# A change to a kernel

A Trainium2 kernel in raw Bass. Each change is traced through the code before it is run; then its result is given, and at the end why.

## The inputs

From the reference program:

~~~python
D_MODEL = 1024
BATCH = 1
SEQ = 256
DEPTH = 1
HEAD_DIM = 64
ATT_WIDTH = D_MODEL // 2
RWKV_WIDTH = D_MODEL - ATT_WIDTH
ATT_HEADS = ATT_WIDTH // HEAD_DIM
RWKV_HEADS = RWKV_WIDTH // HEAD_DIM
MIX_WIDTH = ATT_WIDTH + RWKV_WIDTH
DILATED_PATTERNS = ((128, 1), (512, 4), (2048, 16))
DECAY_LORA = 64
AAA_LORA = 64
GATE_LORA = 128
SHIFT_WIDTH = 3 * RWKV_WIDTH + DECAY_LORA + AAA_LORA + GATE_LORA
IN_WIDTH = 3 * ATT_WIDTH + SHIFT_WIDTH
PEER_N_KEYS = 128
PEER_N_EXPERTS = PEER_N_KEYS * PEER_N_KEYS
PEER_HEADS = 8
PEER_KEY_DIM = 256
PEER_TOPK = 16
PEER_TOKEN_BLOCK = 128
NORM_EPS = 1e-6
LNX_EPS = 64e-5
MASK_VALUE = -1e30
DEPTH_2 = 2
ROPE_THETA = 10000.0
GM_HEADS = D_MODEL // 2 // HEAD_DIM
GM_CHUNK = 128
NSA_HEADS = D_MODEL // 2 // HEAD_DIM
NSA_KV = NSA_HEADS // 4
NSA_HPG = NSA_HEADS // NSA_KV
CMP_LEN = 32
CMP_STRIDE = 16
SEL_BLOCK = 64
SEL_TOPN = 8
WINDOW = 512
Q_BLOCK = 128
POOL_WIDTH = D_MODEL // 2
POOL_WINDOWS = (2, 4, 8, 16)
S5_GROUP_CH = 16
def setup_inputs(seed=0):
    out = dict(first_inputs(seed))
    for name, value in second_inputs(seed + 1).items():
        if name != "x":
            out[name + "_2"] = value
    return out
def setup_inputs(seed=0):
    import zlib
    import numpy as np
    out = dict(_drawn_inputs(seed))
    spreads = {}
    factors = {'norm1_g': 2.911,
     'q_norm_g': 8.0,
     'k_norm_g': 8.0,
     'w_decay_up': 5.082,
     'k_k': 3.239,
     'lnx_g': 5.521,
     'lnx_b': 31.437,
     'norm2_g': 7.29}
    for name, (base, spread) in spreads.items():
        noise = np.random.default_rng([zlib.crc32(name.encode()), seed]).standard_normal(out[name].shape)
        drawn = base * np.exp(spread * noise) if base else spread * noise
        out[name] = __import__('jax').numpy.asarray(drawn.astype(out[name].dtype))
    for name, factor in factors.items():
        out[name] = (out[name] * factor).astype(out[name].dtype)
    return out
~~~

## The kernel

This version passes the check below. Parts that the changes do not touch are left out, as marked.

~~~python
from contextlib import ExitStack, contextmanager
import numpy as np
import concourse.bass as bass
from concourse import mybir
F32 = mybir.dt.float32
F32R = mybir.dt.float32r
U32 = mybir.dt.uint32
ACT = mybir.ActivationFunctionType
ALU = mybir.AluOpType
AXX = mybir.AxisListType.X
P = 128
S = 256
TT = S // P
D = 1024
KT = D // P
HD = 64
NH = 8
RING = 6
# ... lines 19 to 23 left out
TOPK = 16
SLOTS = NH * TOPK
NEG = -1e30
NC_CMP = (S - 32) // 16 + 1
S5T = 16
NORM_EPS = 1e-6
T_ADA, T_IN_TOK, T_IN, T_OUT, T_QUERY = 16, 4, 22, 8, 16
ADA_LATE, LATE_RING = 32, 6
# ... lines 32 to 36 left out
for _name, _n in (("c", 8), ("ada_b", 48), ("norm1_g", 8), ("mu_prev", 14), ("mu_next", 14), ("w_decay0", 8), ("a_gate0", 8),
                  ("k_k", 4), ("k_a", 4), ("r_k", 4), ("lnx_g", 4), ("lnx_b", 4), ("norm2_g", 8), ("q_norm_g", 1),
                  ("k_norm_g", 1), ("norm_w", 48), ("final", 8), ("pool_scale", 4), ("s5_d", 4), ("lam_re", S5T),
                  ("lam_im", S5T), ("log_dt", S5T)):
    VEC[_name] = (_at, _at + _n)
    _at += _n
NVEC = _at
MATS = ["ident", "ones", "blockones", "rotate"]
for _d in range(2):
    MATS += [f"strict{_d}", f"upto{_d}"]
# ... lines 47 to 52 stand in the diff
    a, b = t[:, None], t[None, :]
    out = np.zeros((len(MATS), P, P), np.float32)
# ... lines 55 to 60 stand in the diff
        rot[(m + half, m) if m % HD < half else (m - half, m)] = -1 if m % HD < half else 1
    out[MAT["rotate"]] = rot
    i, j = np.arange(P)[:, None] % HALF, np.arange(HALF)[None, :]
    for d in range(2):
        later = (b > a) if d == 0 else (b < a)
        out[MAT[f"strict{d}"]] = later
        out[MAT[f"upto{d}"]] = later | (a == b)
        mine = slice(d * HALF, (d + 1) * HALF)
        after = (j > i) if d == 0 else (j < i)
        out[MAT["half_ident"]][:, mine] = i == j
        out[MAT["half_strict"]][:, mine] = after
        for n in (1,) + LEVELS:
            out[MAT[f"half_level{n}"]][:, mine] = after & (i // (2 * n) == j // (2 * n)) & (i // n != j // n)
        out[MAT["half_row"]][:, mine] = (~after) & (i // 2 == j // 2) & (i != j)
    return out
class counter:
    def __init__(self):
        self.now = 0
    def __call__(self):
        self.now += 1
        return self.now
    def one(self):
        self.now += 1
        return 1
# ... lines 85 to 92 left out
def build(nc, A):
    with ExitStack() as ctx:
        def sb(name, shape, dt=F32, where=ctx):
            return where.enter_context(nc.sbuf_tensor(name, shape, dt))
# ... lines 97 to 100 left out
        hT = sb("hT", [P, KT, S])
# ... lines 102 to 104 left out
        mix = sb("mix", [P, KT, S])
        sq = sb("sq", [P, KT, S])
# ... lines 107 to 109 left out
        mod = sb("mod", [P, 48])
        gs = sb("gs", [P, 2, KT])
        ps = ctx.enter_context(nc.psum_tensor("ps", [P, 8, 512], F32))
# ... lines 113 to 116 left out
        table_in = sem("table_in")
        stored = sem("stored")
        tables = counter()
        sets = [[sem(f"stage{j}_{i}") for i in range(42)] for j in range(2)]
        stages = [0]
        stream = [0]
        def vec(name, i=0):
            return vecs[:, VEC[name][0] + i:VEC[name][0] + i + 1]
        def vec_all(name):
            return vecs[:, VEC[name][0]:VEC[name][1]]
        def mat(name):
            return mats[:, MAT[name], :]
        @contextmanager
        def stage():
            mine, other = sets[stages[0] % 2], sets[1 - stages[0] % 2]
            again = stages[0] > 0
            stages[0] += 1
            with nc.Block() as block:
                if again:
                    @block.gpsimd
                    def _(pool):
                        pool.sem_clear(range(other[0].num, other[0].num + len(other)))
                yield block, mine
# ... lines 140 to 161 left out
        def product(out, tile, k, source, start, stop, turns=0, token_major=False, src=None):
            n = split_no(tile) % PAIRS
            cols = slice(k * S, (k + 1) * S) if token_major else slice(k * P, (k + 1) * P)
# ... lines 165 to 170 left out
        def product_both(out, tile, k, source, start, stop):
            n = split_no(tile) % PAIRS
            cols = slice(k * P, (k + 1) * P)
# ... lines 174 to 198 left out
                        last = nc.tensor.matmul(ps[:, 0, 0:S], mat("ones"), sq[:, k, :], start=(k == 0),
                                                stop=(k == KT - 1))
# ... lines 201 to 217 left out
        def mean_square(pe, squared, summed, bank=7):
            for k in range(KT):
                pe.wait_ge(squared, k + 1)
                last = nc.tensor.matmul(ps[:, bank, 0:S], mat("ones"), sq[:, k, :], start=(k == 0), stop=(k == KT - 1))
            last.then_inc(summed, 1)
        def take_rstd(dve, summed, scaled, root, inverted, bank=7):
            dve.wait_ge(summed, 1)
            nc.vector.tensor_scalar(rstd[:, :], ps[:, bank, 0:S], 1.0 / D, NORM_EPS, ALU.mult, ALU.add
                                    ).then_inc(scaled, 1)
            dve.wait_ge(root, 1)
            nc.vector.reciprocal(rstd[:, :], rstd[:, :]).then_inc(inverted, 1)
            dve.wait_ge(inverted, 1)
        cs = sb("cs", [P, KT])
        with ExitStack() as tmp, stage() as (block, (c_ready, columns, v, squared, summed, scaled, root, inverted, vecs_in,
# ... lines 232 to 235 left out
            def _(sp):
                for i in range(RING):
                    sp.dma_start(ring[:, i, :], A["stream"][i]).then_inc(loaded[i], 16)
                sp.dma_start(xT[:, :, :], A["xT"].rearrange("(k p) t -> p k t", p=P)).then_inc(x_in, 16)
                refill(sp, first, T_ADA)
            @block.scalar
            def _(act):
                act.dma_start(vecs[:, :], A["vecs"]).then_inc(vecs_in, 16)
                act.dma_start(mats[:, :, :], A["mats"].rearrange("m p n -> p m n")).then_inc(mats_in, 16)
                act.wait_ge(vecs_in, 16)
                nc.scalar.activation(cs[:, :], vec_all("c"), ACT.Silu).then_inc(c_ready, 1)
                act.wait_ge(x_in, 16)
                for k in range(KT):
                    nc.scalar.activation(sq[:, k, :], xT[:, k, :], ACT.Square).then_inc(squared, 1)
                act.wait_ge(scaled, 1)
                nc.scalar.activation(rstd[:, :], rstd[:, :], ACT.Sqrt).then_inc(root, 1)
# ... lines 252 to 254 left out
            def _(dve):
                dve.wait_ge(c_ready, 1)
                for i in range(T_ADA):
                    total, k, slot = acc[:, i // KT, :], i % KT, i % RING
                    if i == T_ADA - 3:
                        dve.wait_ge(summed, 1)
                        nc.vector.tensor_scalar(rstd[:, :], ps[:, 7, 0:S], 1.0 / D, NORM_EPS, ALU.mult, ALU.add
                                                ).then_inc(scaled, 1)
# ... lines 263 to 270 left out
                dve.wait_ge(root, 1)
                nc.vector.reciprocal(rstd[:, :], rstd[:, :]).then_inc(inverted, 1)
                low(dve, T_ADA)
                dve.wait_ge(columns, 1)
                nc.vector.tensor_tensor(mod[:, 0:T_ADA], ps[:, 0, 0:T_ADA], vec_all("ada_b")[:, 0:T_ADA], ALU.add
                                        ).then_inc(v, 1)
# ... lines 277 to 280 left out
            def _(pe):
                def column(u):
                    pe.wait_ge(tiles_freed, KT * (u + 1))
                    for j in range(KT):
                        last = nc.tensor.matmul(ps[:, 0, u * KT + j:u * KT + j + 1], acc[:, u, j * P:(j + 1) * P],
                                                mat("ones")[:, 0:1], start=True, stop=True)
                    return last
                pe.wait_ge(mats_in, 16)
                mean_square(pe, squared, summed)
                column(0)
                column(1).then_inc(columns, 1)
        late_in = [sem(f"late_in{i}") for i in range(LATE_RING)]
        late_used = sem("late_used")
        def late_load(sp, i):
            if i >= LATE_RING:
                sp.wait_ge(late_used, i - LATE_RING + 1)
# ... lines 297 to 303 stand in the diff
            else:
                dve.wait_ge(late_used, i)
# ... lines 306 to 319 stand in the diff
                low_part = sb(f"low_part{first}", [P, 2, S], where=tmp)
                whole = None if copies else sb(f"whole{first}", [P, 2, S], where=tmp)
                total = tok_count + count
                splits = min(total, TOTAL - AHEAD - first)
                def bank(i):
                    return i - tok_count + tok_count // 2
                @block.sync
                def _(sp):
                    if loads:
                        loads(sp)
# ... lines 330 to 339 stand in the diff
                        for k in range(KT):
                            act.wait_ge(normed, k + 1)
                            if keep:
                                nc.scalar.activation(srch[:, k, :], src[:, k, :], ACT.Copy).then_inc(src_high, 1)
                            else:
                                nc.scalar.activation(srch[:, k, :], src[:, k, :], ACT.Identity, bias=norm[1](k)
                                                     ).then_inc(src_high, 1)
                    else:
                        split_high(act, src, gain, src_high)
                    if gain:
                        for k in range(KT):
                            nc.scalar.activation(sq[:, k, :], src[:, k, :], ACT.Square).then_inc(squared, 1)
                        high(act, first + AHEAD)
                        act.wait_ge(scaled, 1)
                        nc.scalar.activation(rstd[:, :], rstd[:, :], ACT.Sqrt).then_inc(root, 1)
                    elif not tok_count:
                        high(act, first + AHEAD)
                    def square(k):
                        act.wait_ge(written, k + 1)
                        nc.scalar.activation(sq[:, k, :], xT[:, k, :], ACT.Square).then_inc(squared, 1)
                    def copy_low(i, turns=0):
                        act.wait_ge(tiles_used, turns * RING + (split_no(first + i) + 1))
                        b = bank(i) % 2
                        nc.scalar.activation(low_part[:, b, :], ps[:, b, S:2 * S], ACT.Copy).then_inc(low_copied, 1)
# ... lines 364 to 383 left out
                    if stats:
                        square(count - 2)
                        square(count - 1)
                        act.wait_ge(scaled, 1)
                        nc.scalar.activation(rstd[:, :], rstd[:, :], ACT.Sqrt).then_inc(root, 1)
                @block.tensor
                def _(pe):
                    for i in range(tok_count):
# ... lines 392 to 394 left out
                        for k in range(KT // 2):
# ... lines 396 to 398 left out
                            for t in range(TT):
                                begins, ends = i % 2 == 0 and k == 0, i % 2 == 1 and k == KT // 2 - 1
                                cols = slice(t * P, (t + 1) * P)
# ... lines 402 to 498 left out
        def one(tensor, i):
            return tensor[:, bass.ds(i, 1), :].rearrange("p a t -> p (a t)")
        def swiglu(gain, aside=None, stats=False):
            with ExitStack() as tmp, stage() as (block, (src_high, src_low, squared, summed, scaled, root, inverted,
# ... lines 503 to 604 left out
                def _(dve):
# ... lines 606 to 632 left out
                    for b in range(4):
                        pair = xT[:, 2 * b:2 * b + 2, :].rearrange("p a t -> p (a t)")
# ... lines 635 to 638 left out
        def attention(pairs, out, tag, late_of=None):
# ... lines 640 to 654 left out
            with ExitStack() as tmp, stage() as (block, (scored, shifted, maxed, exped, probs_ready, turned, turned_back,
# ... lines 656 to 719 left out
                def _(dve):
                    n = counter()
                    def shift(p):
                        u = pairs[p]
                        W = sum(u["w"])
                        b = p % 2 * 2
                        own = sc[:, p % DEEP, :, 0:W]
                        dve.wait_ge(scored, p + 1)
                        if p >= DEEP:
                            dve.wait_ge(turned, 2 * (p - DEEP) + 2)
                        nc.vector.scalar_tensor_tensor(own, ps[:, b:b + 2, 0:W], HD ** -0.5, u["bias"], ALU.mult, ALU.add
                                                       ).then_inc(shifted, 1)
                        dve.wait_ge(shifted, p + 1)
                        if u["w"][0] == u["w"][1]:
                            nc.vector.tensor_reduce(stat[:, p, 0], own.rearrange("p x (t n) -> p x t n", t=TT), AXX, ALU.max,
                                                    negate=True).then_inc(maxed, 2)
                        else:
                            for t in range(TT):
                                nc.vector.tensor_reduce(stat[:, p, 0, :, t], own[:, :, columns(u, t)], AXX, ALU.max,
                                                        negate=True).then_inc(maxed, 1)
                        if small[p]:
                            dve.wait_ge(maxed, 2 * p + 2)
                            each = own.rearrange("p x (t n) -> p x t n", t=TT)
                            nc.vector.tensor_tensor(each, each, stat[:, p, 0].unsqueeze(3).broadcast_to(
                                [P, 2, TT, u["w"][0]]), ALU.add).then_inc(lowered, 1)
                    def settle():
                        dve.wait_ge(v, n.now)
                    def weigh(p):
                        u = pairs[p]
                        own = sc[:, p % DEEP, :, 0:sum(u["w"])]
                        dve.wait_ge(exped, exps_until(p))
                        if small[p]:
                            nc.vector.tensor_reduce(stat[:, p, 1], own.rearrange("p x (t n) -> p x t n", t=TT), AXX, ALU.add
                                                    ).then_inc(v, n.one())
                            settle()
                        nc.vector.reciprocal(stat[:, p, 2], stat[:, p, 1]).then_inc(v, n.one())
                        settle()
                        if u.get("gate") is not None:
                            nc.vector.tensor_tensor(stat[:, p, 2], stat[:, p, 2], u["gate"], ALU.mult).then_inc(v, n.one())
                            settle()
                        if u["w"][0] == u["w"][1]:
                            each = own.rearrange("p x (t n) -> p x t n", t=TT)
                            nc.vector.tensor_tensor(each, each, stat[:, p, 2].unsqueeze(3).broadcast_to(
                                [P, 2, TT, u["w"][0]]), ALU.mult).then_inc(probs_ready, 1)
                        else:
                            for t in range(TT):
                                part = own[:, :, columns(u, t)]
                                nc.vector.tensor_tensor(part, part, stat[:, p, 2, :, t:t + 1].broadcast_to(
                                    [P, 2, u["w"][t]]), ALU.mult).then_inc(*((probs_ready, 1) if t else (v, n.one())))
                            settle()
# ... lines 770 to 775 left out
                def _(act):
                    def exp(p):
                        u = pairs[p]
                        if small[p]:
                            act.wait_ge(lowered, sum(small[0:p + 1]))
                            own = sc[:, p % DEEP, :, 0:sum(u["w"])]
                            nc.scalar.activation(own, own, ACT.Exp).then_inc(exped, 1)
                            return
                        act.wait_ge(maxed, 2 * p + 2)
                        for x in range(2):
                            for t in range(TT):
                                own = sc[:, p % DEEP, x, columns(u, t)]
                                nc.scalar.activation(own, own, ACT.Exp, bias=stat[:, p, 0, x, t:t + 1],
                                                     accum_out=stat[:, p, 1, x, t:t + 1]).then_inc(exped, 1)
# ... lines 790 to 802 left out
                    for step in range(NP + 4):
                        if step < NP:
                            exp(step)
# ... lines 806 to 808 left out
                            copy_out(ends.index(step - 4))
        mixer = ExitStack()
        zT = sb("zT", [P, T_IN, S], where=mixer)
        vtok = sb("vtok", [P, TT, 512], where=mixer)
        wkv = ExitStack()
        alpha, beta, kappa, rho = (sb(n, [P, 2, 4, S], where=wkv) for n in ("alpha", "beta", "kappa", "rho"))
        gT = sb("gT", [P, 4, S], where=wkv)
# ... lines 816 to 906 stand in the diff
        feat = ExitStack()
        lora = sb("lora", [P, 2, 512], where=feat)
        g_up = sb("g_up", [P, 512], where=feat)
        logw = sb("logw", [P, 2, 4, S], where=feat)
# ... lines 911 to 922 stand in the diff
                nc.scalar.activation(zT[0:64, 20, :], zT[0:64, 20, :], ACT.Tanh).then_inc(squashed, 1)
                nc.scalar.activation(zT[:, 21, :], zT[:, 21, :], ACT.Sigmoid).then_inc(squashed, 1)
                for d in range(2):
                    act.wait_ge(raised, 8 * d + 8)
                    for j in range(4):
                        bank, col = 4 * d + j // 2, j % 2 * S
                        nc.scalar.activation(logw[:, d, j, :], ps[:, bank, col:col + S], ACT.Sigmoid,
                                             bias=vec("w_decay0", 4 * d + j)).then_inc(sig_done, 1)
                        nc.scalar.activation(aa[:, d, j, :], ps[:, bank + 2, col:col + S], ACT.Sigmoid,
                                             bias=vec("a_gate0", 4 * d + j)).then_inc(sig_done, 1)
            @block.tensor
            def _(pe):
                pe.wait_ge(ups_in, 32)
                pe.wait_ge(squashed, 2)
                for d in range(2):
                    for j in range(4):
                        bank, col = 4 * d + j // 2, j % 2 * S
                        nc.tensor.matmul(ps[:, bank, col:col + S], lora[0:64, d, j * P:(j + 1) * P], zT[0:64, 20, :],
# ... lines 941 to 946 stand in the diff
                    nc.vector.tensor_scalar(kk[:, j, :], kT[:, j, :], vec("k_k", j), None, ALU.mult).then_inc(v, 1)
# ... lines 948 to 1010 stand in the diff
                                          ).then_inc(v, n.one())
                    dve.wait_ge(v, n.now)
                    nc.vector.tensor_tensor(chunks, chunks, mid[:, d, :].unsqueeze(2).broadcast_to([P, 8, P]),
                                            ALU.subtract).then_inc(v, n.one())
                    dve.wait_ge(v, n.now)
                    pair = (cum[:, d], logw[:, d]) if d == 0 else (logw[:, d], cum[:, d])
                    nc.vector.tensor_tensor(off[:, d], pair[0], pair[1], ALU.subtract).then_inc(exp_in, 1)
                    dve.wait_ge(exp_in, d + 1)
# ... lines 1019 to 1068 stand in the diff
        bk_tok = sb("bk_tok", [P, 2, 2, 512], where=solve)
        with stage() as (block, (turned, *_)):
            jobs = [(v_tok[:, c, :], vT, c) for c in range(2)]
            jobs += [(bk_tok[:, d, i, :], (beta, kappa)[i][:, d], d) for d in range(2) for i in range(2)]
            @block.tensor
            def _(pe):
                for n, (_, src, c) in enumerate(jobs):
                    for j in range(4):
                        last = nc.tensor.transpose(ps[:, n, j * P:(j + 1) * P], src[:, j, c * P:(c + 1) * P],
                                                   mat("ident"))
# ... lines 1079 to 1109 left out
        def rows(h):
# ... lines 1111 to 1113 left out
        for first_chunk in (True, False):
            chunk = [0, 1] if first_chunk else [1, 0]
            cols = [slice(c * P, c * P + P) for c in chunk]
            with stage() as (block, (lt_done, x0_done, extra_done, w, *each)):
# ... lines 1118 to 1125 left out
                def _(pe):
# ... lines 1127 to 1155 left out
                    for d in range(2):
# ... lines 1157 to 1161 left out
                        for h in range(NH):
                            for b in range(2):
                                mine = slice(chunk[d] * P + b * HALF, chunk[d] * P + (b + 1) * HALF)
# ... lines 1165 to 1270 left out
                def _(dve):
# ... lines 1272 to 1319 left out
                    for d in range(2):
                        dve.wait_ge(y_ready[d], 1)
                        mine = ysum[:, chunk[d], :].rearrange("p (j q e) -> p q j e", q=2, e=HD)
# ... lines 1323 to 1386 left out
        project(T_OUT, mix, add_gated(16), stats=True)
# ... lines 1388 to 1401 left out
        with ExitStack() as tmp, stage() as (block, (counted, exp_in, exped, gates_done, dotted, gelued, weighed,
# ... lines 1403 to 1408 left out
            row = sb("row", [P, ROWS, 2 * D], where=tmp)
# ... lines 1410 to 1514 left out
            def _(act):
                def gate_exp(head):
                    t, cols = head // NH, slice(head % NH * TOPK, (head % NH + 1) * TOPK)
# ... lines 1518 to 1726 left out
        swiglu(norm_w(0, 0), stats=True)
# ... lines 1728 to 2201 left out
        swiglu(norm_w(1, 2), stats=True)
# ... lines 2203 to 2305 left out
    half = HD // 2
    inv = np.float32(10000.0) ** (-np.arange(half, dtype=np.float32) / half)
# ... lines 2308 to 2323 left out
~~~

## The check

Each version is built for the chip and then run in the instruction-level simulator with its race detector on. The run must end, and the outputs must be finite and agree with the reference within bounds. A version can fail by a data race, a semaphore race, a deadlock, NaN or inf, wrong values, a read of memory that it has not written, or a refusal by the build. The simulator fills memory that was never written with NaN and refuses most reads of bytes that still belong to an earlier tile.

## Change 1, to the kernel above

~~~diff
--- before.py
+++ after.py
@@ -47,6 +47,8 @@
 HALF = P // 2
 LEVELS = (2, 4, 8, 16, 32)
 MATS += ["half_ident", "half_strict", "half_row"] + [f"half_level{b}" for b in (1,) + LEVELS]
+MATS += ["pick", "spread0", "spread1"]
+QUARTER = P // 4
 MAT = {n: i for i, n in enumerate(MATS)}
 def constant_matrices():
     t = np.arange(P)
@@ -55,6 +57,12 @@
     out[MAT["ident"]] = a == b
     out[MAT["ones"]] = 1
     out[MAT["blockones"]] = a // HD == b // HD
+    for x in range(2):
+        mine = slice(x * HD, (x + 1) * HD)
+        for pair in range(2):
+            out[MAT["pick"]][mine, pair * QUARTER + 2 * pair + x] = 1
+            out[MAT[f"spread{pair}"]][2 * pair + x::QUARTER, mine] = 1
+        out[MAT["pick"]][t // QUARTER % 2 == x, 2 * QUARTER + x] = 1
     half = HD // 2
     rot = np.zeros((P, P), np.float32)
     for m in range(P):
@@ -297,7 +305,7 @@
             sp.dma_start(late_slot(i), A["ada_late"][i]).then_inc(late_in[i % LATE_RING], 16)
         def late_add(dve, i):
             k, slot = i % KT, i % LATE_RING
-            total = late_sum(i // KT)
+            total = late_sum
             dve.wait_ge(late_in[slot], 16 * (i // LATE_RING + 1))
             if k == 0:
                 last = nc.vector.tensor_scalar(total, late_slot(i), cs[:, k:k + 1], None, ALU.mult)
@@ -306,14 +314,38 @@
                 last = nc.vector.scalar_tensor_tensor(total, late_slot(i), cs[:, k:k + 1], total, ALU.mult,
                                                       ALU.add)
             last.then_inc(late_used, 1)
-        def late_column(pe, u):
-            pe.wait_ge(late_used, KT * (u + 1))
+        def quarter_rows(q):
+            return slice(q * QUARTER, (q + 1) * QUARTER)
+        def late_column(pe):
+            pe.wait_ge(late_used, KT)
             for j in range(KT):
-                last = nc.tensor.matmul(ps[:, 7, u * KT + j:u * KT + j + 1], late_sum(u)[:, j * P:(j + 1) * P],
-                                        mat("ones")[:, 0:1], start=True, stop=True)
+                last = nc.tensor.matmul(ps[:, 7, j:j + 1], late_sum[:, j * P:(j + 1) * P], mat("ones")[:, 0:1],
+                                        start=True, stop=True)
             return last
+        c_wide = mix[:, 7, :].rearrange("p (k m) -> p k m", m=QUARTER)
+        def late_rows(pe, pair, bank):
+            for n in range(2):
+                i = 2 * pair + n
+                pe.wait_ge(late_in[i % LATE_RING], 16 * (i // LATE_RING + 1))
+                for half in range(2):
+                    at = (2 * n + half) * QUARTER
+                    last = nc.tensor.matmul(ps[at:at + QUARTER, bank, :], c_wide[:, i % KT, :],
+                                            late_slot(i)[:, half * 512:(half + 1) * 512], start=(pair % 4 == 0),
+                                            stop=(pair % 4 == 3))
+            last.then_inc(late_used, 2)
+        def late_turn(u, rows):
+            for c in range(4):
+                at = 8 * u + 2 * c
+                last = nc.tensor.matmul(ps[:, 7, at:at + 2], rows[:, c * P:(c + 1) * P],
+                                        mat("pick")[:, 2 * QUARTER:2 * QUARTER + 2], start=True, stop=True)
+            return last
+        def late_mod(u):
+            cols = slice(16 + 8 * u, 24 + 8 * u)
+            return nc.vector.tensor_tensor(mod[:, cols].rearrange("p (h c) -> p h c", h=2),
+                                           ps[:, 7, 8 * u:8 * u + 8].rearrange("p (c h) -> p h c", h=2),
+                                           vec_all("ada_b")[:, cols].rearrange("p (h c) -> p h c", h=2), ALU.add)
         def project(count, src, evacuate, tok_count=0, tok_evacuate=None, gain=None, copies=False, norm=None, keep=False,
-                    stats=False, late_count=0, loads=None):
+                    stats=False, late_count=0, loads=None, last_loads=None):
             with ExitStack() as tmp, stage() as (block, (bank_free, src_high, src_low, squared, summed, scaled, root,
                                                          inverted, low_copied, normed, shifting, written, *_)):
                 first = take(tok_count + count)
@@ -330,10 +362,12 @@
                     if late_count:
                         for i in range(total):
                             refill(sp, first + i, 1)
-                            if i < late_count:
+                            if i < late_count + LATE_RING:
                                 late_load(sp, i)
                     else:
                         refill(sp, first, total)
+                    if last_loads:
+                        last_loads(sp)
                 @block.scalar
                 def _(act):
                     if norm:
@@ -816,91 +850,132 @@
         bonus = sb("bonus", [P, 4, S], where=wkv)
         ysum = sb("ysum", [P, 2, 512], where=wkv)
         carry = sb("carry", [P, 2, 4], where=wkv)
-        LATE_W_IN = 20
+        LATE_W_IN, LATE_PREP = KT, 3 * KT
         def late_slot(i):
             slot = i % LATE_RING
             return (alpha, beta, kappa)[slot // 2][:, slot % 2].rearrange("p a t -> p (a t)")
-        def late_sum(u):
-            return (hT[:, 0:4, :], hT[:, 4:8, :], mix[:, 4:8, :], ysum[:, :, :])[u].rearrange("p a t -> p (a t)")
+        late_sum = hT[:, 0:4, :].rearrange("p a t -> p (a t)")
+        attn = ExitStack()
+        bias = sb("bias", [P, NH, TT, S], where=attn)
+        def load_bias(sp):
+            for h in range(NH):
+                sp.dma_start(bias[:, h, :, :], A["attn_bias"][h].rearrange("(t p) k -> p t k", p=P)
+                             ).then_inc(table_in, 16)
         def copy_in(i, high_part, low_part):
             return nc.vector.tensor_tensor(one(zT, i), high_part, low_part, ALU.add)
         project(T_IN, hT, copy_in, T_IN_TOK,
                 lambda i, src: nc.vector.tensor_copy(vtok[:, :, i * S:(i + 1) * S], src), copies=True,
-                norm=(lambda k: gs[:, 0, k:k + 1], lambda k: mod[:, k:k + 1]), late_count=LATE_W_IN)
-        attn = ExitStack()
-        bias = sb("bias", [P, NH, TT, S], where=attn)
-        with ExitStack() as tmp, stage() as (block, (squared, summed, scaled, root, v, c0_ready, weighted, before_in,
-                                                     both_in, late_summed, *_)):
-            root_qk = rho[:, :, :, :].rearrange("p d a t -> p (d a t)")
+                norm=(lambda k: gs[:, 0, k:k + 1], lambda k: mod[:, k:k + 1]), late_count=LATE_W_IN,
+                last_loads=load_bias)
+        with ExitStack() as tmp, stage() as (block, (squared, summed, scaled, root, inverted, spread, c0_ready, c_ready,
+                                                     weighted, before_in, both_in, late_summed, late_copied,
+                                                     late_turned, *_)):
+            root_qk = gT[:, 0, :]
             c0 = sb("c0", [P, 14], where=tmp)
-            shiftd = sb("shiftd", [P, 14, S], where=tmp)
+            shift_rest = sb("shift_rest", [P, 6, S], where=tmp)
             qk = zT[:, 0:8, :].rearrange("p a t -> p (a t)")
             zr = zT[:, 8:22, :]
+            EARLY_SHIFTS = 6
+            def shifted(i):
+                return rho[:, i // 4, i % 4, :] if i < 8 else shift_rest[:, i - 8, :]
             @block.sync
             def _(sp):
-                for h in range(NH):
-                    sp.dma_start(bias[:, h, :, :], A["attn_bias"][h].rearrange("(t p) k -> p t k", p=P)
-                                 ).then_inc(table_in, 16)
-                    tables()
+                for i in range(LATE_W_IN + LATE_RING, LATE_PREP):
+                    late_load(sp, i)
                 sp.wait_ge(table_in, 16 * NH)
             @block.scalar
             def _(act):
+                def weigh(i):
+                    nc.scalar.activation(shifted(i), zr[:, i, :], ACT.Copy, scale=c0[:, i:i + 1]
+                                         ).then_inc(weighted, 1)
                 nc.scalar.activation(sq[:, :, :].rearrange("p a t -> p (a t)"), qk, ACT.Square).then_inc(squared, 1)
                 act.wait_ge(c0_ready, 2)
-                for i in range(14):
-                    nc.scalar.activation(shiftd[:, i, :], zr[:, i, :], ACT.Copy, scale=c0[:, i:i + 1]
-                                         ).then_inc(weighted, 1)
-                act.wait_ge(scaled, 4)
+                for i in range(EARLY_SHIFTS):
+                    weigh(i)
+                act.wait_ge(scaled, 1)
                 nc.scalar.activation(root_qk, root_qk, ACT.Sqrt).then_inc(root, 1)
+                for i in range(EARLY_SHIFTS, 14):
+                    weigh(i)
+                for u in (1, 2):
+                    act.wait_ge(late_used, KT * (u + 1))
+                    nc.scalar.activation(ysum[:, u - 1, :], ps[:, 4 + u, :], ACT.Copy).then_inc(late_copied, 1)
             @block.tensor
             def _(pe):
                 pe.wait_ge(squared, 1)
-                for b in range(4):
-                    nc.tensor.matmul(ps[:, b, :], mat("blockones"),
-                                     sq[:, 2 * b:2 * b + 2, :].rearrange("p a t -> p (a t)"),
-                                     start=True, stop=True).then_inc(summed, 1)
-                late_column(pe, 0)
-                late_column(pe, 1).then_inc(late_summed, 1)
+                for pair in range(2):
+                    for q in range(4):
+                        last = nc.tensor.matmul(ps[quarter_rows(q), 0, 0:S],
+                                                mat("pick")[:, pair * QUARTER:(pair + 1) * QUARTER],
+                                                sq[:, 2 * q + pair, :], start=(pair == 0), stop=(pair == 1))
+                last.then_inc(summed, 1)
+                pe.wait_ge(c_ready, 2)
+                for pair in range(4, 7):
+                    late_rows(pe, pair, 5)
+                pe.wait_ge(inverted, 1)
+                for pair in range(2):
+                    for q in range(4):
+                        last = nc.tensor.matmul(ps[:, 1 + q, pair * S:(pair + 1) * S],
+                                                mat(f"spread{pair}")[quarter_rows(q), :], root_qk[quarter_rows(q), :],
+                                                start=True, stop=True)
+                last.then_inc(spread, 1)
+                late_rows(pe, 7, 5)
+                late_column(pe).then_inc(late_summed, 1)
+                for pair in range(8, 12):
+                    late_rows(pe, pair, 6)
+                for u in (1, 2):
+                    pe.wait_ge(late_copied, u)
+                    last = late_turn(u, ysum[:, u - 1, :])
+                last.then_inc(late_turned, 1)
             @block.vector
             def _(dve):
-                n = counter()
                 nc.vector.tensor_tensor(c0[:, :], vec_all("mu_prev"), vec_all("mu_next"), ALU.add).then_inc(c0_ready, 1)
+                nc.vector.memset(mix[:, 7, :], 0.0).then_inc(c_ready, 1)
                 dve.wait_ge(c0_ready, 1)
                 nc.vector.tensor_scalar(c0[:, :], c0[:, :], -1.0, 1.0, ALU.mult, ALU.add).then_inc(c0_ready, 1)
-                for i in range(14 + 2):
+                dve.wait_ge(c_ready, 1)
+                nc.vector.tensor_copy(c_wide[:, :, 0:1], cs[:, :].unsqueeze(2)).then_inc(c_ready, 1)
+                def shift(i):
                     if i < 14:
                         dve.wait_ge(weighted, i + 1)
-                        nc.vector.scalar_tensor_tensor(shiftd[:, i, 1:S], zr[:, i, 0:S - 1], vec("mu_prev", i),
-                                                       shiftd[:, i, 1:S], ALU.mult, ALU.add).then_inc(before_in, 1)
+                        nc.vector.scalar_tensor_tensor(shifted(i)[:, 1:S], zr[:, i, 0:S - 1], vec("mu_prev", i),
+                                                       shifted(i)[:, 1:S], ALU.mult, ALU.add).then_inc(before_in, 1)
                     if i >= 2:
                         k = i - 2
                         dve.wait_ge(before_in, k + 1)
-                        nc.vector.scalar_tensor_tensor(shiftd[:, k, 0:S - 1], zr[:, k, 1:S], vec("mu_next", k),
-                                                       shiftd[:, k, 0:S - 1], ALU.mult, ALU.add).then_inc(both_in, 1)
-                for b in range(4):
-                    dve.wait_ge(summed, b + 1)
-                    nc.vector.tensor_scalar(root_qk[:, 512 * b:512 * b + 512], ps[:, b, :], 1.0 / HD, NORM_EPS,
-                                            ALU.mult, ALU.add).then_inc(scaled, 1)
+                        nc.vector.scalar_tensor_tensor(shifted(k)[:, 0:S - 1], zr[:, k, 1:S], vec("mu_next", k),
+                                                       shifted(k)[:, 0:S - 1], ALU.mult, ALU.add).then_inc(both_in, 1)
+                for i in range(EARLY_SHIFTS - 2):
+                    shift(i)
+                dve.wait_ge(summed, 1)
+                nc.vector.tensor_scalar(root_qk, ps[:, 0, 0:S], 1.0 / HD, NORM_EPS, ALU.mult, ALU.add).then_inc(scaled, 1)
+                for i in range(EARLY_SHIFTS - 2, EARLY_SHIFTS + 1):
+                    shift(i)
                 dve.wait_ge(root, 1)
-                nc.vector.reciprocal(root_qk, root_qk).then_inc(v, 1)
-                dve.wait_ge(v, n())
+                nc.vector.reciprocal(root_qk, root_qk).then_inc(inverted, 1)
+                for i in range(EARLY_SHIFTS + 1, 14 + 2):
+                    shift(i)
+                dve.wait_ge(spread, 1)
                 for b, name in enumerate(("q_norm_g", "k_norm_g")):
                     cols = slice(1024 * b, 1024 * b + 1024)
-                    nc.vector.scalar_tensor_tensor(qk[:, cols], qk[:, cols], vec(name), root_qk[:, cols], ALU.mult,
-                                                   ALU.mult)
+                    nc.vector.scalar_tensor_tensor(qk[:, cols], qk[:, cols], vec(name),
+                                                   ps[:, 1 + 2 * b:3 + 2 * b, :].rearrange("p b n -> p (b n)"),
+                                                   ALU.mult, ALU.mult)
                 dve.wait_ge(late_summed, 1)
-                nc.vector.tensor_tensor(mod[:, 16:32], ps[:, 7, 0:16], vec_all("ada_b")[:, 16:32], ALU.add)
+                dve.wait_ge(late_turned, 1)
+                nc.vector.tensor_tensor(mod[:, 16:24], ps[:, 7, 0:KT], vec_all("ada_b")[:, 16:24], ALU.add)
+                late_mod(1)
+                late_mod(2)
             @block.gpsimd
             def _(pool):
                 for i in range(14):
                     pool.wait_ge(both_in, i + 1)
-                    nc.gpsimd.tensor_copy(zr[:, i, :], shiftd[:, i, :])
+                    nc.gpsimd.tensor_copy(zr[:, i, :], shifted(i))
         def head(tensor, i):
             return [tensor[x * HD:(x + 1) * HD, i, :] for x in range(2)]
         attention([dict(j=j, q=head(zT, j), k=head(zT, 4 + j), w=(S, S),
                         bias=bias[:, 2 * j:2 * j + 2, :, :].rearrange("p x t k -> p x (t k)"),
                         v=[[vtok[:, t, h * HD:(h + 1) * HD] for t in range(TT)] for h in (2 * j, 2 * j + 1)])
-                   for j in range(4)], mix, "dilated", range(LATE_W_IN, LATE_W_IN + LATE_RING))
+                   for j in range(4)], mix, "dilated", range(LATE_PREP, LATE_PREP + LATE_RING))
         attn.close()
         rT, kT, vT = zT[:, 8:12, :], zT[:, 12:16, :], zT[:, 16:20, :]
         flat = "p a t -> p (a t)"
@@ -911,12 +986,13 @@
         aa = sb("aa", [P, 2, 4, S], where=feat)
         kk = sb("kk", [P, 4, S], where=feat)
         omka = sb("omka", [P, 4], where=feat)
-        with stage() as (block, (ups_in, squashed, raised, sig_done, v, kk_scaled, summed, *_)):
+        half_rk = sb("half_rk", [P, 4], where=feat)
+        with stage() as (block, (ups_in, squashed, raised, sig_done, v, *_)):
             @block.sync
             def _(sp):
                 sp.dma_start(lora[:, :, :], A["lora_up"]).then_inc(ups_in, 16)
                 sp.dma_start(g_up[:, :], A["g_up"]).then_inc(ups_in, 16)
-                for i in range(LATE_W_IN + LATE_RING, ADA_LATE):
+                for i in range(LATE_PREP + LATE_RING, ADA_LATE):
                     late_load(sp, i)
             @block.scalar
             def _(act):
@@ -941,6 +1017,9 @@
                                          start=True, stop=True).then_inc(raised, 1)
                         nc.tensor.matmul(ps[:, bank + 2, col:col + S], lora[64:128, d, j * P:(j + 1) * P],
                                          zT[64:128, 20, :], start=True, stop=True).then_inc(raised, 1)
+                pe.wait_ge(sig_done, 4)
+                for pair in range(LATE_PREP // 2, ADA_LATE // 2):
+                    late_rows(pe, pair, 0)
             @block.vector
             def _(dve):
                 for j in range(4):
@@ -948,63 +1027,75 @@
                 nc.vector.tensor_scalar(omka[:, :], vec_all("k_a"), -1.0, 1.0, ALU.mult, ALU.add)
                 dve.wait_ge(v, 4)
                 nc.vector.tensor_tensor(sq[:, 0:4, :], kk[:, :, :], kk[:, :, :], ALU.mult)
-                for i in range(LATE_W_IN, ADA_LATE):
-                    late_add(dve, i)
-                dve.wait_ge(sig_done, 16)
-                nc.vector.tensor_scalar(logw[:, :, :, :].rearrange("p d a t -> p (d a t)"),
-                                        logw[:, :, :, :].rearrange("p d a t -> p (d a t)"),
-                                        -float(np.exp(-0.5)), None, ALU.mult)
-        with ExitStack() as tmp, stage() as (block, (summed, gated, kk_ready, exp_in, exps, v, w, kb_ready, bonus_sum,
-                                                     g_done, kk_root, carry_in, late_summed, mod_in, *_)):
+                nc.vector.tensor_scalar(half_rk[:, :], vec_all("r_k"), 0.5, None, ALU.mult)
+        with ExitStack() as tmp, stage() as (block, (summed, gated, kk_ready, exp_in, exps, v, kb_ready, bonus_sum, g_done,
+                                                     kk_root, kk_inverted, spread, kd_in, carry_in, late_copied,
+                                                     late_turned, mod_in, *_)):
+            DECAY = float(np.exp(-0.5))
             cum = zT[:, 0:8, :].rearrange("p (d a) t -> p d a t", d=2)
             inv2 = hT[:, :, :].rearrange("p (d a) t -> p d a t", d=2)
-            inv = sq[:, 0:4, :]
-            kd = vtok[:, :, :].rearrange("p a (b t) -> p (a b) t", t=S)
+            kk_root_at = sq[:, 0, :]
+            kd = [vtok[:, :, :].rearrange("p a (b t) -> p (a b) t", t=S), sq[:, 4:8, :]]
+            bonus_k = sq[:, 0:4, :]
+            def spread_out(j):
+                return ps[:, 6 if j < 2 else 1, j % 2 * S:j % 2 * S + S]
             off = logw[:, :, :, :]
             mid = sb("mid", [P, 2, 8], where=tmp)
             @block.tensor
             def _(pe):
-                for b in range(2):
-                    nc.tensor.matmul(ps[:, b, :], mat("blockones"), sq[:, 2 * b:2 * b + 2, :].rearrange(flat),
-                                     start=True, stop=True).then_inc(summed, 1)
+                for j in range(4):
+                    last = nc.tensor.matmul(ps[quarter_rows(j), 1, 0:S], mat("pick")[:, 0:QUARTER], sq[:, j, :],
+                                            start=True, stop=True)
+                last.then_inc(summed, 1)
                 for j in range(4):
                     nc.tensor.matmul(ps[:, 2 + j // 2, j % 2 * S:j % 2 * S + S], g_up[:, j * P:(j + 1) * P],
                                      zT[:, 21, :], start=True, stop=True).then_inc(gated, 1)
-                late_column(pe, 2)
-                late_column(pe, 3).then_inc(late_summed, 1)
-                pe.wait_ge(kb_ready, 1)
+                pe.wait_ge(kk_inverted, 1)
+                for j in (0, 2, 1, 3):
+                    last = nc.tensor.matmul(spread_out(j), mat("spread0")[quarter_rows(j), :],
+                                            kk_root_at[quarter_rows(j), :], start=True, stop=True)
+                last.then_inc(spread, 1)
+                pe.wait_ge(late_copied, 1)
+                late_turn(3, ysum[:, 0, :]).then_inc(late_turned, 1)
+                pe.wait_ge(kb_ready, 4)
                 for b in range(2):
-                    nc.tensor.matmul(ps[:, 4 + b, :], mat("blockones"), sq[:, 4 + 2 * b:6 + 2 * b, :].rearrange(flat),
+                    nc.tensor.matmul(ps[:, 4 + b, :], mat("blockones"), bonus_k[:, 2 * b:2 * b + 2, :].rearrange(flat),
                                      start=True, stop=True).then_inc(bonus_sum, 1)
             @block.scalar
             def _(act):
-                act.wait_ge(kk_ready, 2)
-                nc.scalar.activation(inv[:, :, :], inv[:, :, :], ACT.Sqrt).then_inc(kk_root, 1)
+                act.wait_ge(kk_ready, 1)
+                nc.scalar.activation(kk_root_at, kk_root_at, ACT.Sqrt).then_inc(kk_root, 1)
+                nc.scalar.activation(ysum[:, 0, :], ps[:, 0, :], ACT.Copy).then_inc(late_copied, 1)
+                for d in range(2):
+                    for j in range(4):
+                        nc.scalar.activation(kd[d][:, j, :], aa[:, d, j, :], ACT.Identity, scale=vec("k_a", j),
+                                             bias=omka[:, j:j + 1]).then_inc(kd_in, 1)
                 act.wait_ge(gated, 4)
                 nc.scalar.activation(gT[:, :, :].rearrange(flat), ps[:, 2:4, :].rearrange("p b n -> p (b n)"),
                                      ACT.Copy).then_inc(g_done, 1)
                 for d in range(2):
                     act.wait_ge(exp_in, d + 1)
-                    upto, sign = (cum, 1.0) if d == 0 else (off, -1.0)
+                    upto, sign = (cum, -DECAY) if d == 0 else (off, DECAY)
                     before = off if d == 0 else cum
-                    nc.scalar.activation(rho[:, d], upto[:, d], ACT.Exp).then_inc(exps, 1)
-                    nc.scalar.activation(inv2[:, d], upto[:, d], ACT.Exp, scale=-1.0).then_inc(exps, 1)
+                    nc.scalar.activation(rho[:, d], upto[:, d], ACT.Exp, scale=-DECAY).then_inc(exps, 1)
+                    nc.scalar.activation(inv2[:, d], upto[:, d], ACT.Exp, scale=DECAY).then_inc(exps, 1)
                     nc.scalar.activation(alpha[:, d], before[:, d], ACT.Exp, scale=sign).then_inc(exps, 1)
                 act.wait_ge(carry_in, 2)
-                nc.scalar.activation(carry[:, :, :], carry[:, :, :], ACT.Exp)
+                nc.scalar.activation(carry[:, :, :], carry[:, :, :], ACT.Exp, scale=-DECAY)
             @block.vector
             def _(dve):
                 n = counter()
-                for b in range(2):
-                    dve.wait_ge(summed, b + 1)
-                    nc.vector.tensor_scalar(inv[:, 2 * b:2 * b + 2, :].rearrange(flat), ps[:, b, :], 1e-12, None,
-                                            ALU.max).then_inc(kk_ready, 1)
+                dve.wait_ge(summed, 1)
+                nc.vector.tensor_scalar(kk_root_at, ps[:, 1, 0:S], 1e-12, None, ALU.max).then_inc(kk_ready, 1)
                 for d in range(2):
                     for j in range(4):
                         for c in range(2):
                             cols = slice(c * P, c * P + P)
                             nc.vector.tensor_tensor_scan(cum[:, d, j, cols], mat("ones"), logw[:, d, j, cols], 0.0,
                                                          ALU.mult, ALU.add).then_inc(v, n.one())
+                    if d == 0:
+                        dve.wait_ge(kk_root, 1)
+                        nc.vector.reciprocal(kk_root_at, kk_root_at).then_inc(kk_inverted, 1)
                     dve.wait_ge(v, n.now)
                     chunks = cum[:, d].rearrange("p a (c t) -> p (a c) t", t=P)
                     nc.vector.tensor_copy(mid[:, d, :], chunks[:, :, P // 2 - 1:P // 2].rearrange("p a b -> p (a b)")
@@ -1019,50 +1110,36 @@
                     nc.vector.tensor_tensor(carry[:, d, :], cum[:, d, :, P - 1:P].rearrange("p a b -> p (a b)"),
                                             off[:, d, :, P:P + 1].rearrange("p a b -> p (a b)"),
                                             ALU.subtract if d == 0 else ALU.add).then_inc(carry_in, 1)
-                dve.wait_ge(kk_root, 1)
-                nc.vector.reciprocal(inv[:, :, :], inv[:, :, :]).then_inc(v, n.one())
+                dve.wait_ge(spread, 1)
+                for b, bank in ((0, 6), (1, 1)):
+                    nc.vector.tensor_tensor(kk[:, 2 * b:2 * b + 2, :].rearrange(flat),
+                                            kk[:, 2 * b:2 * b + 2, :].rearrange(flat), ps[:, bank, :], ALU.mult
+                                            ).then_inc(v, n.one())
+                for d in range(2):
+                    dve.wait_ge(kd_in, 4 * d + 4)
+                    nc.vector.tensor_tensor(kd[d], kd[d], kT, ALU.mult).then_inc(v, n.one())
                 dve.wait_ge(v, n.now)
-                nc.vector.tensor_tensor(kk[:, :, :], kk[:, :, :], inv[:, :, :], ALU.mult).then_inc(v, n.one())
-                dve.wait_ge(v, n.now)
-                nc.vector.tensor_tensor(inv[:, :, :], aa[:, 0], aa[:, 1], ALU.add).then_inc(v, n.one())
-                dve.wait_ge(v, n.now)
-                nc.vector.tensor_scalar(inv[:, :, :].rearrange(flat), inv[:, :, :].rearrange(flat), 0.5, None,
-                                        ALU.mult).then_inc(v, n.one())
+                nc.vector.tensor_tensor(bonus_k, kd[0], kd[1], ALU.add).then_inc(v, n.one())
                 dve.wait_ge(v, n.now)
                 for j in range(4):
-                    nc.vector.tensor_scalar(inv[:, j, :], inv[:, j, :], vec("k_a", j), omka[:, j:j + 1], ALU.mult,
-                                            ALU.add).then_inc(v, n.one())
-                dve.wait_ge(v, n.now)
-                nc.vector.tensor_tensor(inv[:, :, :], inv[:, :, :], kT, ALU.mult).then_inc(v, n.one())
-                dve.wait_ge(v, n.now)
-                for j in range(4):
-                    nc.vector.scalar_tensor_tensor(sq[:, 4 + j, :], inv[:, j, :], vec("r_k", j), rT[:, j, :],
-                                                   ALU.mult, ALU.mult).then_inc(kb_ready if j == 3 else w, 1)
-                dve.wait_ge(kb_ready, 1)
-                dve.wait_ge(w, 3)
+                    nc.vector.scalar_tensor_tensor(bonus_k[:, j, :], bonus_k[:, j, :], half_rk[:, j:j + 1], rT[:, j, :],
+                                                   ALU.mult, ALU.mult).then_inc(kb_ready, 1)
                 for d in range(2):
-                    dve.wait_ge(v, n.now)
-                    for j in range(4):
-                        nc.vector.tensor_scalar(kd[:, j, :], aa[:, d, j, :], vec("k_a", j), omka[:, j:j + 1],
-                                                ALU.mult, ALU.add).then_inc(v, n.one())
                     nc.vector.tensor_tensor(beta[:, d], kk[:, :, :], aa[:, d], ALU.mult).then_inc(v, n.one())
-                    dve.wait_ge(v, n.now)
-                    nc.vector.tensor_tensor(kd[:, :, :], kd[:, :, :], kT, ALU.mult).then_inc(v, n.one())
                     dve.wait_ge(exps, 3 * d + 3)
-                    dve.wait_ge(v, n.now)
-                    nc.vector.tensor_tensor(kappa[:, d], kd[:, :, :], inv2[:, d], ALU.mult).then_inc(v, n.one())
-                    nc.vector.tensor_tensor(beta[:, d], beta[:, d], inv2[:, d], ALU.mult).then_inc(v, n.one())
+                    nc.vector.tensor_tensor(kappa[:, d], kd[d], inv2[:, d], ALU.mult).then_inc(v, n.one())
                     nc.vector.tensor_tensor(alpha[:, d], alpha[:, d], kk[:, :, :], ALU.mult).then_inc(v, n.one())
                     nc.vector.tensor_tensor(rho[:, d], rho[:, d], rT, ALU.mult).then_inc(v, n.one())
+                    dve.wait_ge(v, n.now - 3)
+                    nc.vector.tensor_tensor(beta[:, d], beta[:, d], inv2[:, d], ALU.mult).then_inc(v, n.one())
+                dve.wait_ge(late_turned, 1)
+                late_mod(3).then_inc(mod_in, 1)
+                dve.wait_ge(mod_in, 1)
+                nc.vector.scalar_tensor_tensor(gs[:, 1, :], mod[:, 32:40], 1.0, vec_all("norm2_g"), ALU.add, ALU.mult)
                 dve.wait_ge(bonus_sum, 2)
                 for b in range(2):
                     nc.vector.tensor_tensor(bonus[:, 2 * b:2 * b + 2, :].rearrange(flat), ps[:, 4 + b, :],
                                             vT[:, 2 * b:2 * b + 2, :].rearrange(flat), ALU.mult)
-                dve.wait_ge(late_summed, 1)
-                nc.vector.tensor_tensor(mod[:, 32:48], ps[:, 7, 16:32], vec_all("ada_b")[:, 32:48], ALU.add
-                                        ).then_inc(mod_in, 1)
-                dve.wait_ge(mod_in, 1)
-                nc.vector.scalar_tensor_tensor(gs[:, 1, :], mod[:, 32:40], 1.0, vec_all("norm2_g"), ALU.add, ALU.mult)
         feat.close()
         solve = ExitStack()
         v_tok = vtok
~~~

### Trace

1. Hunks in order.
- Constants: `pick`, `spread0`, `spread1` and `QUARTER` = 32; `mats` grows by 3 × 512 B.
- Late helpers: `late_sum` becomes one buffer. `late_rows` writes 32-partition strips of one bank, `late_turn` and `late_mod` use bank 7, and `c_wide` lies in `mix[:, 7]`.
- `project`: `last_loads` is added, and late loads run to `late_count + LATE_RING`.
- Before `project`: `LATE_W_IN` 8, `LATE_PREP` 24, and `bias` is allocated and loaded there; `tables()` is gone.
- Prep stage: banks 0, 1-4, 5, 6, 7; `shifted` in `rho` and `shift_rest`; `root_qk` in `gT[:, 0]`.
- Feat stage: `late_rows` into bank 0, `half_rk`, decay scaling removed.
- Key stage: sums in bank 1, spread into banks 6 and 1, `kd`, `bonus_k`, decay folded into the exps, `late_turn(3)`.

2. Constants. `pick[mine, pair * QUARTER + 2 * pair + x]` sets columns 0,1 and 34,35. The stationary slice for pair 1 is 32:64, so its outputs are rows 2,3 of a strip. `spread1[2+x::32, mine]` reads rows 2,3 back. Pair 0 uses rows 0,1. Tile t = 2q+pair lands in bank 1+q, column 256·pair, which is flat offset 256t and matches `qk[:, cols]`. Unused rows hold 0, then eps, which is finite after sqrt and reciprocal.

3. Do the accumulation groups clear each other? In prep, bank 0 is opened by `start=(pair == 0)` once per quadrant. The Trainium skill's PSUM page limits that clear to the bank and the quadrants written. Pair 1 adds per quadrant. `late_rows` does the same: quadrants 0,1 for n=0 and 2,3 for n=1, opened at pair 4, 8, 12 and closed at 7, 11, 15. Values stand.

4. Late ring. Project loads 0..13; load 13 waits `late_used` 8, reached by late_add 7. Prep: pairs 4,5,6 use tiles 8..13 and raise it to 14. Loads 14..19 wait 9..14, and pair 7 raises it to 16. Loads 20..23 wait 15..18, and pair 8 gives 18. Pair 11 ends at 24. Attention loads 24..29 need at most 24. Feat loads 30,31 need 25,26, and pair 12 gives 26. Tile 24 waits 16·5 = 80 on slot 0, whose loads up to it are 0,6,12,18,24. One load per slot is in flight, and no cycle appears.

5. ACT copies bank 5 after `late_used` 16 and bank 6 after 24, exactly the end of pairs 7 and 11. `late_turn` follows `late_copied`. Columns 8u+2c+h map to half·4+c in `late_mod`: u=1 fills mod 24:32, u=2 fills 32:40, u=3 fills 40:48. Column 16:24 comes from `late_column`.

6. Is `c_wide` whole when read? The memset increments `c_ready`, the copy waits for 1 and makes 2, and PE waits 2. Attention pairs have j 0..3, so the printed output index suggests mix tiles 0..3; the copying lines are left out.

7. Prep order. DVE shifts 0..3 need weighted 4; ACT gives 6, then waits `scaled`. DVE raises `scaled` before shifts 4..6. Shift 6 needs weighted 7, which follows the Sqrt, whose only wait is `scaled`. The chain advances. Pool copies tile i after `both_in` i+1, after all readers of `zr[:, i]`. `rho` is outside `late_slot`, so ring DMA does not touch shifted tiles.

8. Row tiles in prep: `mat(f"spread{pair}")[quarter_rows(q), :]` uses row strip q and writes bank 1+q. Each bank is fed by one row strip only, so different row tiles never share a bank there.

9. Feat: bank 0 is reused after `sig_done` 4. Increments are logw0, aa0, logw1, aa1, so both reads of bank 0 are complete. Its ACT reader is in the next stage.

10. Decay algebra: the scans, midpoint, `off` and `carry` are linear, so raw sums with scale -DECAY or DECAY give the former exponents. The d=1 sign becomes DECAY, matching -1 × -DECAY. `half_rk` times kd0+kd1 equals the former average.

11. Key stage buffers. `kk_root_at` overwrites sq tile 0 after `summed`, so PE has read it. `bonus_k` is written after `spread`. `wait_ge(v, n.now - 3)` covers the beta product before its second use. `kd[0]` in `vtok` and `kd[1]` in sq 4:8 are unused by others in this stage.

12. Key stage spread: `for j in (0, 2, 1, 3)` with `spread_out(j)` = `ps[:, 6 if j < 2 else 1, ...]`. j=0 reads row strip 0:32 and writes bank 6, j=2 reads 64:96 into bank 1, j=1 reads 32:64 into bank 6, j=3 reads 96:128 into bank 1. All outputs span all 128 partitions. Does anything order j=0 against j=1? Only the last has `.then_inc(spread, 1)`, and no wait stands between them. The TensorE page gives about 4 ns between starts of matmuls on different row groups, while 256 columns take over 100 ns. So j=2 in between does not keep j=0 and j=1 apart, nor does j=1 keep j=2 and j=3 apart. In-order completion gives no exclusion while both stream. The PSUM page says two TensorE writes from different row tiles of one tiling mode into one bank and quadrant collide, and that software must synchronise them. Disjoint columns do not help, since the rule is by bank and quadrant.

13. Does an earlier wait close it? `pe.wait_ge(kk_inverted, 1)` precedes all four and `late_copied` follows them. It stays open.

14. Table count: the old loop called `tables()` eight times; `load_bias` does not. The stage's own wait is the literal `16 * NH` and is still right. Any later reader of the counter is left out, so this is only a secondary risk of a wait 128 too low.

15. Space: `bias` (16 KiB) now overlaps project temporaries, and `shiftd` shrank from 14 to 6 KiB. The total cannot be formed.

16. Weighing: ring, values and stage waits hold. The first fault shown by printed lines is the unsynchronised row tiles sharing banks 6 and 1, a PSUM bank conflict. Whether the check treats the alternating order as enough is the main doubt. The forecast is a race.

Verdict before the run: it fails with a data race (chance of passing: 46 in 100).

### Result

The version failed with a data race.

~~~text
PsumBankConflict: PSUM bank conflict (core 0): PE WRITE(ps) and the earlier PE WRITE(ps) both use PSUM bank 6, partitions 0-31, and nothing orders them: the earlier instruction is PE instruction #641 and engine PE is only synchronized with PE instructions through #636. PSUM collision: two Tensor Engine matmuls from different row tiles (stationary operands at SBUF partitions 0 and 32, tiling mode 32x128) write the same PSUM bank quadrant (partitions 0-127 and 0-127) without ordering. The PE array runs different row tiles of one tiling mode concurrently; on trn2 this is NRT error 1004 (PSUM_COLLISION) at 4 or more fp32 columns per matmul and silently wrong sums at 1-2 columns.
Prior Instruction I-1568 :  PE Matmult wait:S[stage1_10]>=1 out=[dt.float32@ps_set+3072:[[4096, 128], [1, 256]]] in=[dt.float32@sq_set:[[2048, 32], [1, 256]], dt.float32@mats_set+2304:[[2560, 32], [1, 128]]] start_tensor_calc=True stop_tensor_calc=True tile_size=(32, 128) tile_position=(0, 0) 
Current Instruction I-1570 :  PE Matmult out=[dt.float32@ps_set+3328:[[4096, 128], [1, 256]]] in=[dt.float32@sq_set+65536:[[2048, 32], [1, 256]], dt.float32@mats_set+84224:[[2560, 32], [1, 128]]] start_tensor_calc=True stop_tensor_calc=True tile_size=(32, 128) tile_position=(32, 0) 
~~~

## Trying a fix

Step 12 found it: I-1568 is j=0 (strip 0, bank 6, offset 3072), I-1570 is j=1 (strip 32, offset 3328). Bank 1 repeats it for j=2, 3. Each strip needs its own bank; 4 and 5 are idle. Step 14's dropped count is restored.

~~~diff
--- before.py
+++ after.py
@@ -860,4 +860,5 @@
         def load_bias(sp):
             for h in range(NH):
+                tables()
                 sp.dma_start(bias[:, h, :, :], A["attn_bias"][h].rearrange("(t p) k -> p t k", p=P)
                              ).then_inc(table_in, 16)
@@ -1039,5 +1040,5 @@
             bonus_k = sq[:, 0:4, :]
             def spread_out(j):
-                return ps[:, 6 if j < 2 else 1, j % 2 * S:j % 2 * S + S]
+                return ps[:, (6, 1, 4, 5)[j], 0:S]
             off = logw[:, :, :, :]
             mid = sb("mid", [P, 2, 8], where=tmp)
@@ -1112,8 +1113,6 @@
                                             ALU.subtract if d == 0 else ALU.add).then_inc(carry_in, 1)
                 dve.wait_ge(spread, 1)
-                for b, bank in ((0, 6), (1, 1)):
-                    nc.vector.tensor_tensor(kk[:, 2 * b:2 * b + 2, :].rearrange(flat),
-                                            kk[:, 2 * b:2 * b + 2, :].rearrange(flat), ps[:, bank, :], ALU.mult
-                                            ).then_inc(v, n.one())
+                for j in range(4):
+                    nc.vector.tensor_tensor(kk[:, j, :], kk[:, j, :], spread_out(j), ALU.mult).then_inc(v, n.one())
                 for d in range(2):
                     dve.wait_ge(kd_in, 4 * d + 4)
~~~

Strips 0 to 3 now write banks 6, 1, 4 and 5. The bonus matmuls reuse 4 and 5 only after `kb_ready`, which follows DVE's wait on all four products. `n.one()` absorbs two more increments, and `tables` again ends eight higher for likely later readers. No space is added. A later fault in left-out lines is the remaining risk; a pass is likely. Chance of passing: 82 in 100.

The patched version passed the check.

The pass bears out one bank per strip as a cure; the patched version was not run on a chip. It gives up two products for four smaller ones, and banks 4 and 5 serve twice. The `tables()` line restores the old count, but its need is a guess at left-out readers, and the race did not involve it.

## Why change 1 failed

The deciding rule, that different row tiles of one tiling mode may not write one bank quadrant unordered, stands in the message and in the Trainium skill's PSUM page. The old kernel used full 128-row `blockones` matmuls there and had no row tiles to overlap. A chip would meet the fault too: at 256 fp32 columns the message and the page give error 1004.

The trace in hindsight. The trace's forecast was right. Step 12 decided it, and step 13 ruled out the surrounding waits.

The ring counts of step 4 (loads 0..13, waits to 26, 80 on slot 0), the signs of step 10 and the single row strip per bank of step 8 recount correctly.

Steps 4, 6, 14 and 15 rested in part on left-out lines. The patched version keeps the late ring, the `bias` placement and the `c_wide` buffer, so its pass settles that none of them fails this check. It restores the `tables()` calls. The doubt in step 16, whether alternating order suffices, is settled by the message: it does not.

To carry over. When a 128-row matmul is replaced by matmuls on row strips, list the row strip, the PSUM bank and the output quadrants of each. Two strips of one tiling mode may share a bank quadrant only with a real wait or an explicit drain between them; another matmul issued in between is no wait.
